# A change to a kernel

A Trainium2 kernel in raw Bass. Each change is traced through the code before it is run; then its result is given, and at the end why.

## The inputs

From the reference program:

~~~python
D_MODEL = 1024
BATCH = 1
SEQ = 512
DEPTH = 1
DEC_BATCH = 8
DEC_SEQ = 4
PAST_LEN = 2048
PAGE_SIZE = 128
EPS = 1e-6
N_MEM = 256
POOL_WINDOWS = (2, 4, 8, 16)
POOL_GROUP = 128
POOL_WIDTH = POOL_GROUP * len(POOL_WINDOWS)
POOL_HIST = max(POOL_WINDOWS) - 1
MLA_HEADS = 8
Q_LORA = 384
KV_LORA = 256
QK_NOPE = 64
QK_ROPE = 32
V_HEAD = 64
ROPE_BASE = 10000.0
ATTN_BLOCK = 128
X_HEADS = 4
X_HEAD_DIM = 128
X_WIDTH = X_HEADS * X_HEAD_DIM
N_BRANCH = 3
SPLITS = (POOL_WIDTH, Q_LORA, KV_LORA, QK_ROPE, X_WIDTH)
IN_WIDTH = sum(SPLITS) + N_BRANCH * D_MODEL
PEER_HEADS = 8
N_KEYS = 128
N_EXPERTS = N_KEYS * N_KEYS
PEER_QDIM = 256
PEER_HALF = PEER_QDIM // 2
PEER_TOPK = 16
PEER_CHUNK = 128
kernel_name = 'pool_mla_memory_peer_hybrid_step'
~~~

The reference program's inputs, by name, type and shape:

~~~text
x_prompt: float32 [1, 512, 1024]
x_sample: float32 [8, 4, 1024]
cache_kv_latent: float32 [1, 160, 128, 256]
cache_k_rope: float32 [1, 160, 128, 32]
state_pool: float32 [1, 8, 15, 512]
cache_mem_k: float32 [1, 8, 256, 4, 128]
cache_mem_v: float32 [1, 8, 256, 4, 128]
page_table: int32 [8, 16]
mem_prompt: float32 [1, 256, 1024]
attn_norm: float32 [1, 1024]
w_in: float32 [1, 1024, 4768]
q_norm: float32 [1, 384]
kv_norm: float32 [1, 256]
w_q_up: float32 [1, 384, 8, 96]
w_uk: float32 [1, 256, 8, 64]
w_uv: float32 [1, 256, 8, 64]
w_pool_grp: float32 [1, 4, 128, 128]
pool_scale: float32 [1, 512]
mem_norm: float32 [1, 1024]
w_mem_k: float32 [1, 1024, 4, 128]
w_mem_v: float32 [1, 1024, 4, 128]
w_pool_out: float32 [1, 512, 1024]
w_mla_out: float32 [1, 512, 1024]
w_x_out: float32 [1, 512, 1024]
w_o: float32 [1, 1024, 1024]
ffn_norm: float32 [1, 1024]
w_peer_q: float32 [1, 1024, 8, 256]
peer_k1: float32 [1, 128, 128]
peer_k2: float32 [1, 128, 128]
peer_u: float32 [1, 16384, 1024]
peer_v: float32 [1, 16384, 1024]
final_norm: float32 [1024]
~~~

## The kernel

This version passes the check below. Parts that the changes do not touch are left out, as marked.

~~~python
from contextlib import ExitStack
import concourse.bass as bass
from concourse import mybir
from concourse.bass import DynSlice, IndirectOffsetOnAxis
ALU = mybir.AluOpType
ACT = mybir.ActivationFunctionType
F32 = mybir.dt.float32
U32 = mybir.dt.uint32
AX_X = mybir.AxisListType.X
P = 128
D = 1024
DK = D // P
EPS = 1e-6
NS = 32
# ... lines 15 to 19 left out
TILES = 1 + SEQ // P
# ... lines 21 to 32 left out
EH, NKEY, TOPK = 8, 128, 16
RING = 14
QUADS = P // 4
QJ = 2 * EH
# ... lines 37 to 51 left out
def stream_units():
    for j, (what, c, w) in enumerate(STREAM):
# ... lines 54 to 56 left out
        elif what in ("u", "qx"):
# ... lines 58 to 91 left out
def hybrid_step(nc, x_prompt, x_sample, cache_lat, cache_kr, state_pool, cache_mk, cache_mv, page_table,
# ... lines 93 to 96 left out
    with ExitStack() as ctx:
        sem = lambda name: ctx.enter_context(nc.semaphore(name))
        ARENA = 207 * 1024
        arena = ctx.enter_context(nc.sbuf_tensor("arena", [P, ARENA // 4], F32))
        bank = ctx.enter_context(nc.psum_tensor("bank", [P, 8, 512], F32))
# ... lines 102 to 167 left out
        psum_b = at(167, [SEQ + HIST])
        ssum_a = at(169.25, [NB, HIST + TS])
        ssum_b = at(170, [NB, HIST + TS])
        pages = at(115.75, [2 * 4, PGRP, LATW])
        wukT = at(45.5, [H, KL])
        qrot = at(52, [NB, H, TS])
        qlat = at(56, [2, NB, H, TS])
        latT = at(164, [2, 2, 512])
        krpT = at(172, [2, 512])
        scor = at(176, [2080])
        prob = at(184.25, [2080])
        probT = at(60, [17, NS])
        olat = at(203.5, [KL])
        olatT = at(54, [2, H, NB, TS])
        osmp = at(58, [512])
        smem = at(115.75, [4, 2, 2, 512])
        smT = at(147.75, [XH, MEM])
        sms = at(151.75, [XH, MEM])
        smpT = at(155.75, [XH, 2, TS])
        smo = at(156, [512])
        kT = at(170, [H, SEQ])
        vtm = at(158, [4, 512])
        mkT = at(166, [XH, MEM])
        prb = at(142, [3, 512])
        prbT = at(148, [2, 4, P])
        otm = at(152, [2, 512])
        wmg = at(62.5, [2, 3, 12, P])
        mgT = at(98.5, [DK, NT])
        sig = at(115.5, [2, 2, HALF])
        mtmp = at(119.75, [2, HALF])
        wo = at(122, [DK, D])
        hall = at(167, [TILES, D])
        hn = at(187, [TILES, D])
        hnT = at(20, [DK, NT])
        wpq = [at(37, [DK, P]), at(41, [DK, P]), at(6, [DK, P])]
        qp = at(45, [2, NT])
        keysT = at(49.25, [2, P])
        keys = at(50.25, [2, P])
        ring = [at(61 + 4 * i, [D]) for i in range(8)] + [at(133 + 4 * i, [D]) for i in range(RING - 8)]
        zw = at(93, [P, NS])
        sc_0 = at(157, [QJ, NKEY])
# ... lines 209 to 214 stand in the diff
        gates = at(4.75, [2, P])
        act_a = at(18, [2, P])
        act_g = at(2, [P])
        wts = at(2.5, [P])
        blockT = at(3.0, [NS])
        cand = at(56.5, [2, 256])
        onehot = at(58.5, [32, 16])
        val = at(51.25, [4, 16])
        vix = at(51.5, [4, 16], U32)
        vixf = at(51.75, [4, 16])
        top, top0 = at(52.0, [2, 16]), at(52.125, [2, 16])
        sel = at(52.25, [2, 16], U32)
        sela = at(52.375, [2, 16], U32)
        selb = at(52.5, [2, 16], U32)
        selaf = at(52.625, [2, 16])
        selbf = at(52.75, [2, 16])
        e1 = at(52.875, [2, 16])
        e2 = at(53.0, [2, 16])
        gexp = at(53.125, [2, 16])
        gs2 = at(53.25, [8])
        gr2 = at(53.375, [8])
        ld_const, ld_gain, ld_w, ld_state = sem("ld_const"), sem("ld_gain"), sem("ld_w"), sem("ld_state")
        zeroed = sem("zeroed")
        ld_x = [sem(f"ld_x{i}") for i in range(3)]
        sqrt_done, xs_done, xT_mm, xT_ev = map(sem, ("sqrt_done", "xs_done", "xT_mm", "xT_ev"))
        ld_ring = [sem(f"ld_ring{i}") for i in range(WRING)]
        st_mm, st_ev = sem("st_mm"), sem("st_ev")
        rstd_read, q_sqrt, q_norm_done, kr_done, c_mm, c_ev_d, c_ev_a = map(
            sem, ("rstd_read", "q_sqrt", "q_norm_done", "kr_done", "c_mm", "c_ev_d", "c_ev_a"))
        qu_mm, qu_ev, qu_rope, qt_mm, qt_ev = map(sem, ("qu_mm", "qu_ev", "qu_rope", "qt_mm", "qt_ev"))
        hi_mm, hi_ev, uo_mm, uo_ev, pool_d, pool_mm, pool_ev = map(
            sem, ("hi_mm", "hi_ev", "uo_mm", "uo_ev", "pool_d", "pool_mm", "pool_ev"))
        ld_pool = sem("ld_pool")
        uk_mm, uk_ev, ql_mm, ql_ev = map(sem, ("uk_mm", "uk_ev", "ql_mm", "ql_ev"))
        ld_page = [sem(f"ld_page{i}") for i in range(8)]
        pt_mm, pt_ev, pt_ed, ps_mm, ps_ev, ps_max, ps_exp, pp_mm, pp_ev, pv_free, pv_mm, pv_ev, po_mm, po_ev = map(
            sem, ("pt_mm", "pt_ev", "pt_ed", "ps_mm", "ps_ev", "ps_max", "ps_exp", "pp_mm", "pp_ev", "pv_free",
                  "pv_mm", "pv_ev", "po_mm", "po_ev"))
        so_mm, so_ev, sot_mm, sot_ev = map(sem, ("so_mm", "so_ev", "sot_mm", "sot_ev"))
        ld_sm0 = 16 * PGRP * NB // 2
        (mt_mm, mt_ev, ms_mm, ms_max, ms_exp, mp_mm, mp_ev, mo_mm, mo_ev, mx_mm, mx_ev) = map(
            sem, ("mt_mm", "mt_ev", "ms_mm", "ms_max", "ms_exp", "mp_mm", "mp_ev", "mo_mm", "mo_ev",
                  "mx_mm", "mx_ev"))
        kv_mm, kv_ev, krk_done = sem("kv_mm"), sem("kv_ev"), sem("krk_done")
        (at_mm, at_max, at_exp, at_tm, at_te, at_pv, at_oe, at_xm, at_xe) = map(
            sem, ("at_mm", "at_max", "at_exp", "at_tm", "at_te", "at_pv", "at_oe", "at_xm", "at_xe"))
        ld_mg = [sem(f"ld_mg{i}") for i in range(2)]
        mg_mm, mg_sig, mg_ev = sem("mg_mm"), sem("mg_sig"), sem("mg_ev")
        ld_wo, wo_mm, wo_ev = sem("ld_wo"), sem("wo_mm"), sem("wo_ev")
        hn_rep, h_sqrt, h_norm, hT_mm, hT_ev = map(sem, ("hn_rep", "h_sqrt", "h_norm", "hT_mm", "hT_ev"))
        ld_keys, key_mm, key_ev = sem("ld_keys"), sem("key_mm"), sem("key_ev")
        ld_pq = [sem(f"ld_pq{i}") for i in range(3)]
        pq_mm, pq_ev, sc_mm, sc_ev = map(sem, ("pq_mm", "pq_ev", "sc_mm", "sc_ev"))
        land = [sem(f"land{i}") for i in range(RING)]
        land0 = [16 * PGRP * NB // 2 if i < 8 else 0 for i in range(RING)]
        (tk_gap, tk_exp, id_next, idt_mm, idt_ev, gelu_done, w_done, wt_mm, z_zero, z_done, u_free, v_free,
         acc_free, hs_zero, ld_hs) = map(sem, (
# ... lines 272 to 277 stand in the diff
        block = ctx.enter_context(nc.Block())
        @block.sync
        def _(sp):
            n_store = 0
            def store(dst, src):
                nonlocal n_store
                n_store += 1
                sp.dma_start(dst, src).then_inc(stored, 16)
            def load_x(i):
                if i >= 3:
                    sp.wait_ge(xT_mm, 2 * (i - 2))
                dst = xin[:, i % 3]
                if i == 0:
                    sp.dma_start(dst[0:NS], x_sample.rearrange("b t d -> (b t) d")).then_inc(ld_x[0], 16)
                elif i < TILES:
                    sp.dma_start(dst, x_prompt[0, (i - 1) * P:i * P]).then_inc(ld_x[i % 3], 16)
                else:
                    m = i - TILES
                    sp.dma_start(dst, mem_prompt[0, m * P:(m + 1) * P]).then_inc(ld_x[i % 3], 16)
            def load_stream(j):
                what, c, w = STREAM[j]
                if j >= WRING:
                    last = max(n for n, u in enumerate(UNITS) if u[0] == j - WRING)
                    sp.wait_ge(st_mm, last + 1)
                if what in ("qkv", "u", "qx"):
                    c += {"qkv": OFF_CQ, "u": OFF_U, "qx": OFF_QX}[what]
                    src = w_in[0][:, c:c + w]
                else:
                    src = (w_mem_k if what == "mk" else w_mem_v)[0].rearrange("d h e -> d (h e)")[:, c:c + w]
                sp.dma_start(wring[:, j % WRING, :, 0:w], src.rearrange("(k p) n -> p k n", p=P)).then_inc(
                    ld_ring[j % WRING], 16)
            sp.dma_start(ident[:], c_ident.rearrange("a p n -> p a n")).then_inc(ld_const, 16)
            sp.dma_start(gattn[:], attn_norm[0].rearrange("(k p) -> p k", p=P), allow_slow_non_contiguous=True).then_inc(ld_const, 16)
            sp.dma_start(gmem[:], mem_norm[0].rearrange("(k p) -> p k", p=P), allow_slow_non_contiguous=True).then_inc(ld_const, 16)
            for i in range(3):
                load_x(i)
            load_stream(0)
            load_stream(1)
            for i in range(3, 7):
                load_x(i)
# ... lines 318 to 399 left out
            for i in range(2 * QJ):
                if i >= 3:
                    sp.wait_ge(pq_mm, i - 2)
                sp.dma_start(wpq[i % 3], wq[:, :, i % QJ]).then_inc(ld_pq[i % 3], 16)
            sp.wait_ge(pq_mm, 2 * QJ)
            sp.dma_start(gfin[:], final_norm.rearrange("(a d) -> a d", a=1).to_broadcast([P, D])).then_inc(ld_gain, 16)
            sp.wait_ge(hs_zero, 1)
            sp.wait_ge(wo_ev, 2 * TILES)
            for j in range(4):
                sp.dma_start(hs[32 * j:32 * j + 8], hall[8 * j:8 * j + 8, TILES - 1]).then_inc(ld_hs, 16)
            for p in range(TILES - 1):
                sp.wait_ge(f_out, p + 1)
                sp.dma_start(y_p[0, p * P:(p + 1) * P], hn[:, p]).then_inc(st_y, 16)
            sp.wait_ge(f_out, TILES)
            ys = y_s.rearrange("b t d -> (b t) d")
            for j in range(4):
                sp.dma_start(ys[8 * j:8 * j + 8], hn[32 * j:32 * j + 8, TILES - 1]).then_inc(st_y, 16)
# ... lines 417 to 421 left out
        def _(pool):
# ... lines 423 to 440 left out
            def gather(s, table, ix):
                pool.indirect_dma_start(out=ring[s % RING], out_offset=None, in_=table[0],
                                        in_offset=IndirectOffsetOnAxis(ap=ix, axis=0)).then_inc(land[s % RING], 16)
            for s, (kind, p, n) in enumerate(ORDER):
                if s == 8:
                    pool.wait_ge(wo_ev, 2 * TILES)
                    pool.memset(zw[:], 0.0).then_inc(z_zero, 1)
                if s >= RING:
                    was, pp, pn = ORDER[s - RING]
# ... lines 450 to 463 left out
        def _(pe):
# ... lines 465 to 482 left out
            def stream(n):
# ... lines 484 to 493 left out
                elif what in ("u", "qx"):
# ... lines 495 to 719 left out
            def prompt_kv(n):
# ... lines 721 to 726 left out
                elif n < 10:
# ... lines 728 to 820 left out
            def resid(i):
                t = (i + 1) % TILES
                for c in range(2):
                    n = 2 * i + c
                    if n >= 4:
                        pe.wait_ge(wo_ev, n - 3)
                    sum_k(bank[0:rows(t), n % 4], lambda k: mgT[:, k, cols(t)],
                          lambda k: wo[:, k, c * 512:(c + 1) * 512], DK).then_inc(wo_mm, 1)
            def turn_h(i):
                r = rows((i + 1) % TILES)
                pe.wait_ge(h_norm, i + 1)
            def turn_h(i):
                r = rows((i + 1) % TILES)
                pe.wait_ge(h_norm, i + 1)
                for c in range(2):
# ... lines 836 to 838 left out
                    for k in range(4):
                        last = turn(bank[:, 4 + n % 2, k * P:k * P + r], hn[0:r, i, (4 * c + k) * P:(4 * c + k + 1) * P], r)
                    last.then_inc(hT_mm, 1)
            def first_queries(q):
# ... lines 843 to 845 left out
                for a in range(4):
                    j = 4 * q + a
                    pe.wait_ge(ld_pq[j % 3], 16 * (j // 3 + 1))
                    sum_k(bank[:, 6, a * P:(a + 1) * P], lambda k: wpq[j % 3][:, k], lambda k: hnT[:, k, pcols(0)],
                          DK).then_inc(pq_mm, 1)
# ... lines 851 to 870 left out
            first_queries(1)
            resid(3)
            first_scores(1)
            turn_h(2)
            first_queries(2)
            resid(4)
            first_scores(2)
            turn_h(3)
            turn_h(4)
            first_queries(3)
            first_scores(3)
            def queries(j):
                i = QJ + j
                pe.wait_ge(ld_pq[i % 3], 16 * (i // 3 + 1))
                pe.wait_ge(pq_ev, 4 + max(j - 1, 0))
                sum_k(bank[:, 4 + j % 2, 0:REST], lambda k: wpq[i % 3][:, k], lambda k: hnT[:, k, P:NT],
                      DK).then_inc(pq_mm, 1)
            def key_scores(j):
                pe.wait_ge(pq_ev, 4 + j + 1)
                pe.wait_ge(sc_ev, 4 + j)
                for t in range(3):
                    pe.matmul(bank[:, 6, t * P:(t + 1) * P], qp[:, j % 2, t * P:(t + 1) * P], keysT[:, j % 2],
                              start=True, stop=True)
                pe.matmul(bank[0:NS, 7, 0:P], qp[:, j % 2, 3 * P:REST], keysT[:, j % 2], start=True,
                          stop=True).then_inc(sc_mm, 1)
            pe.wait_ge(hT_ev, 2 * TILES)
            for j in range(QJ + 1):
                if j < QJ:
                    queries(j)
                if j >= 1:
                    key_scores(j - 1)
            def turn_ids(p):
                pe.wait_ge(id_next, 4 * p + 4)
                if p >= 1:
                    pe.wait_ge(idt_ev, p)
                turn(bank[:, 4, 0:P], idF[:, p % 2], P).then_inc(idt_mm, 1)
            def turn_weights(p):
                pe.wait_ge(w_done, p + 1)
                if p >= 1:
                    pe.wait_ge(z_done, p)
# ... lines 911 to 918 stand in the diff
                    for s in at_slot:
# ... lines 920 to 926 stand in the diff
            turn_ids(0)
            pe.wait_ge(wo_ev, 2 * TILES)
            for p in range(TILES):
                if p < TILES - 1:
                    if p >= 1:
                        turn_ids(p)
                    turn_weights(p)
                weigh(p)
        @block.scalar
        def _(act):
            chain = 0
            def link(ins):
                nonlocal chain
                chain += 1
                ins.then_inc(act_chain, 1)
                act.wait_ge(act_chain, chain)
            def copy(dst, src, scale=1.0):
                return act.activation(dst, src, ACT.Copy, scale=scale)
            def root_mean(r, col, src, width):
                link(act.activation(junk[0:r, 0:width], src, ACT.Square, accum_out=ss[0:r, col:col + 1]))
                return act.activation(std[0:r, col:col + 1], ss[0:r, col:col + 1], ACT.Sqrt, scale=1.0 / width,
                                      bias=eps[0:r])
            act.wait_ge(zeroed, 5)
            def squares(i):
                act.wait_ge(ld_x[i % 3], 16 * (i // 3 + 1))
                r = NS if i == 0 else P
                root_mean(r, i, xin[0:r, i % 3], D).then_inc(sqrt_done, 1)
            def stream_out(n):
                j, what, c, w, m = UNITS[n]
                act.wait_ge(st_mm, n + 1)
                b = 4 + n % 4
                if what == "qkv":
                    last = copy(cqkv[0:rows(m), m, c:c + w], bank[0:rows(m), b, 0:w])
                elif what == "qx":
                    last = copy(qxT[:, c, m * HALF:(m + 1) * HALF], bank[:, b, 0:HALF])
                elif what == "u":
                    if m == 0:
                        copy(uS[:, c, :, HIST:HIST + TS], bank[:, b, 0:NS].rearrange("p (b t) -> p b t", t=TS))
                        copy(unew[:, c], bank[:, b, 0:NS])
                        last = copy(uP[:, c, HIST:HIST + HALF - NS], bank[:, b, NS:HALF])
                    else:
                        last = copy(uP[:, c, HIST + HALF - NS:HIST + SEQ], bank[:, b, 0:HALF])
                else:
                    last = copy(mkv[:, 0 if what == "mk" else 1, m, c:c + w], bank[:, b, 0:w])
# ... lines 971 to 987 left out
            def out_c(t):
# ... lines 989 to 991 left out
                copy(cT[:, :, cols(t)], bank[:, b, 0:2 * P].rearrange("p (k r) -> p k r", k=2)[:, :, 0:r])
                copy(krT[NOPE:QD, cols(t)], bank[NOPE:QD, b, 2 * P:2 * P + r]).then_inc(c_ev_a, 1)
# ... lines 994 to 999 left out
            for t in range(TILES + 1):
                if t < TILES:
# ... lines 1002 to 1004 left out
                    for c in range(2):
                        n = 2 * t + c
                        act.wait_ge(qu_mm, n + 1)
                        copy(qtm[0:r, t % 2, c * 384:(c + 1) * 384], bank[0:r, 4 + n % 4, 0:384]).then_inc(qu_ev, 1)
                if t >= 1:
                    r = rows(t - 1)
                    for c in range(2):
                        n = 2 * (t - 1) + c
                        act.wait_ge(qt_mm, n + 1)
                        copy(qT[0:QD, 4 * c:4 * c + 4, cols(t - 1)],
                             bank[0:QD, n % 4].rearrange("p (k r) -> p k r", k=4)[:, :, 0:r]).then_inc(qt_ev, 1)
            act.wait_ge(hi_mm, 1)
            for g in range(PG):
                last = copy(uS[:, g, :, 0:HIST], bank[:, 0, g * P:g * P + NB * HIST].rearrange("p (b t) -> p b t", b=NB))
            last.then_inc(hi_ev, 1)
            for n in range(4):
                act.wait_ge(uk_mm, n + 1)
                copy(wukT[0:NOPE, 2 * n:2 * n + 2].rearrange("p a b -> p (a b)"), bank[0:NOPE, n]).then_inc(uk_ev, 1)
            act.wait_ge(ql_mm, 1)
            for c in range(2):
                src = bank[:, 4].rearrange("p (h c b t) -> p c b h t", h=H, c=2, b=NB)[:, c]
                copy(qlat[:, c], src).then_inc(ql_ev, 1)
# ... lines 1027 to 1030 left out
            def turn_out(n):
# ... lines 1032 to 1034 left out
                copy(latT[:, n % 2, 0], bank[:, 0]).then_inc(pt_ev, 1)
            def score_out(b, g):
# ... lines 1037 to 1039 left out
                copy(scor[0:NS, g * 512:g * 512 + w], bank[0:NS, 3 + m % 2, 0:w]).then_inc(ps_ev, 1)
# ... lines 1041 to 1063 left out
            copy(moT[:, :, 0:NS], bank[:, 4, 0:4 * NS].rearrange("p (c n) -> p c n", c=4)).then_inc(sot_ev, 1)
            def mem_keys_out(b):
                if b >= 1:
                    act.wait_ge(ms_mm, b)
                for i in range(2):
                    act.wait_ge(mt_mm, 2 * b + i + 1)
                    copy(smT[:, 2 * i:2 * i + 2].rearrange("p a b -> p (a b)"), bank[:, i]).then_inc(mt_ev, 1)
            def prompt_kv_out(n):
# ... lines 1072 to 1074 left out
                elif n < 10:
# ... lines 1076 to 1078 left out
                copy(dst, bank[0:r, 4]).then_inc(kv_ev, 1)
            mem_keys_out(0)
            for b in range(NB + 2):
# ... lines 1082 to 1095 left out
                if b >= 2:
                    act.wait_ge(mx_mm, b - 1)
                    copy(xoT[:, :, (b - 2) * TS:(b - 1) * TS], bank[:, 7, 0:4 * TS].rearrange("p (c n) -> p c n", c=4)).then_inc(
                        mx_ev, 1)
            for u in range(len(ATT) + 6):
# ... lines 1101 to 1108 left out
                if 2 <= u <= len(ATT) + 1:
# ... lines 1110 to 1113 left out
                    copy(prbT[:, u % 2, 0:L // P].rearrange("p a b -> p (a b)"),
                         bank[:, 3 + u % 2, 0:L]).then_inc(at_te, 1)
                for g, (kind, q, _, end) in enumerate(GROUPS):
                    if u - 5 == end:
                        act.wait_ge(at_xm, g + 1)
                        dst = moT if kind == "mla" else xoT
                        copy(dst[:, :, cols(q + 1)], bank[:, 7].rearrange("p (c n) -> p c n", c=4)).then_inc(at_xe, 1)
            for n in range(3 * DK):
                act.wait_ge(mg_mm, n + 1)
                if n >= 2:
                    act.wait_ge(mg_ev, n - 1)
                b = 4 * (n % 2)
                act.activation(sig[:, n % 2], bank[:, b:b + 2, 0:HALF], ACT.Sigmoid).then_inc(mg_sig, 1)
            def resid_mean(i):
                t = (i + 1) % TILES
                act.wait_ge(wo_ev, 2 * (i + 1))
                if i >= 1:
                    act.wait_ge(h_norm, i)
                root_mean(rows(t), 0, hall[0:rows(t), i], D).then_inc(h_sqrt, 1)
            def turn_h_out(i):
                r = rows((i + 1) % TILES)
                for c in range(2):
                    n = 2 * i + c
                    act.wait_ge(hT_mm, n + 1)
                    copy(hnT[:, 4 * c:4 * c + 4, pcols(i)],
                         bank[:, 4 + n % 2].rearrange("p (k r) -> p k r", k=4)[:, :, 0:r]).then_inc(hT_ev, 1)
            def first_queries_out(q):
                act.wait_ge(pq_mm, 4 * (q + 1))
                if q >= 2:
                    act.wait_ge(sc_mm, q - 1)
                copy(qp[:, q % 2, 0:4 * P], bank[:, 6]).then_inc(pq_ev, 1)
            def first_scores_out(q):
                act.wait_ge(sc_mm, q + 1)
                copy(sc_0[:, 4 * q:4 * q + 4].rearrange("p a b -> p (a b)"), bank[:, 7]).then_inc(sc_ev, 1)
            def query_out(j):
                act.wait_ge(pq_mm, QJ + j + 1)
                act.wait_ge(sc_mm, 4 + j - 1)
                copy(qp[:, j % 2, 0:REST], bank[:, 4 + j % 2, 0:REST]).then_inc(pq_ev, 1)
            def scores_out(j):
                act.wait_ge(sc_mm, 4 + j + 1)
                q = j // 4
                copy(sc_r[:, :, j], bank[:, 6, 0:3 * P].rearrange("p (t k) -> p t k", k=P))
                copy(sc_s[32 * q:32 * q + 32, j % 4], bank[0:NS, 7, 0:P]).then_inc(sc_ev, 1)
            def picked_exp(n):
                act.wait_ge(tk_gap, n + 1)
                act.activation(gexp[:], top[:], ACT.Exp).then_inc(tk_exp, 1)
            def gelu(p):
                w = P if p < TILES - 1 else NS
                act.wait_ge(u_free, u_count(p, w - 1))
# ... lines 1163 to 1168 stand in the diff
                    act.wait_ge(z_zero, 1)
                else:
                    act.wait_ge(v_free, QUADS * p)
                w = 32 if p < TILES - 1 else 8
                dst = zw.rearrange("p (j i) c -> p j (i c)", j=4)[:, :, 0:33 * w - 32:33]
                src = bank[:, 5, 0:P] if p < TILES - 1 else blockT[:]
                copy(dst, src.rearrange("p (j i) -> p j i", j=4)).then_inc(z_done, 1)
            def final_mean(p):
                act.wait_ge(acc_free, p + 1)
                if p >= 1:
                    act.wait_ge(f_out, p)
                src = hall[:, p] if p < TILES - 1 else hs[:]
                root_mean(P, 0, src, D).then_inc(f_sqrt, 1)
            resid_mean(0)
            act.wait_ge(key_mm, 1)
            copy(keysT.rearrange("p a b -> p (a b)"), bank[:, 7, 0:2 * P]).then_inc(key_ev, 1)
            turn_h_out(0)
            first_queries_out(0)
            resid_mean(1)
            first_scores_out(0)
            resid_mean(2)
            turn_h_out(1)
            first_queries_out(1)
            picked_exp(0)
            resid_mean(3)
            first_scores_out(1)
            turn_h_out(2)
# ... lines 1196 to 1201 stand in the diff
            first_scores_out(3)
            picked_exp(1)
            for j in range(QJ + 1):
                if j < QJ:
                    query_out(j)
                if j >= 1:
                    scores_out(j - 1)
                if j == 8:
# ... lines 1210 to 1229 stand in the diff
            def link(ins):
                nonlocal chain
                chain += 1
                ins.then_inc(dve_chain, 1)
                dve.wait_ge(dve_chain, chain)
            tt, ts, stt = dve.tensor_tensor, dve.tensor_scalar, dve.scalar_tensor_tensor
            dve.wait_ge(zeroed, 5)
            dve.wait_ge(ld_const, 48)
            def scale_x(i):
                r = NS if i == 0 else P
                dve.wait_ge(sqrt_done, i + 1)
                link(dve.reciprocal(rstd[0:r, i:i + 1], std[0:r, i:i + 1]))
                ts(xin[0:r, i % 3], xin[0:r, i % 3], rstd[0:r, i:i + 1], None, ALU.mult).then_inc(xs_done, 1)
            def out_x(i):
                r = NS if i == 0 else P
                for c in range(2):
                    n = 2 * i + c
                    dve.wait_ge(xT_mm, n + 1)
                    src = bank[:, n % 4].rearrange("p (k r) -> p k r", k=4)[:, :, 0:r]
                    g = (gattn if i < TILES else gmem)[:, 4 * c:4 * c + 4].unsqueeze(2).to_broadcast([P, 4, r])
                    dst = xnT[:, 4 * c:4 * c + 4, cols(i)] if i < TILES else \
                        mnT[:, 4 * c:4 * c + 4, (i - TILES) * P:(i - TILES + 1) * P]
                    tt(dst, src, g, ALU.mult).then_inc(xT_ev, 1)
            for i in range(8):
                if i < 7:
                    scale_x(i)
                if i >= 1:
                    out_x(i - 1)
            dve.wait_ge(ld_gain, 16 * 10)
            for t in range(TILES):
                r = rows(t)
                dve.wait_ge(q_sqrt, 2 * t + 1)
                dve.reciprocal(rstd[0:r, 0:1], std[0:r, 0:1]).then_inc(rstd_read, 1)
                dve.wait_ge(rstd_read, 2 * t + 1)
                ts(cqkv[0:r, t, 0:QL], cqkv[0:r, t, 0:QL], rstd[0:r, 0:1], None, ALU.mult).then_inc(q_norm_done, 1)
                dve.wait_ge(q_sqrt, 2 * t + 2)
                dve.reciprocal(rstd[0:r, 1:2], std[0:r, 0:1]).then_inc(rstd_read, 1)
                dve.wait_ge(rstd_read, 2 * t + 2)
                stt(cqkv[0:r, t, QL:QL + KL], cqkv[0:r, t, QL:QL + KL], rstd[0:r, 1:2], gkv[0:r], ALU.mult,
                    ALU.mult).then_inc(q_norm_done, 1)
            def rope(dst, src, cos, sin, ta, tb):
                half = ROPE // 2
                x1, x2 = src[..., 0:half], src[..., half:ROPE]
                tt(ta[..., 0:half], x1, cos, ALU.mult)
                tt(ta[..., half:ROPE], x2, cos, ALU.mult)
                tt(tb[..., 0:half], x2, sin, ALU.mult)
                link(tt(tb[..., half:ROPE], x1, sin, ALU.mult))
                tt(dst[..., 0:half], ta[..., 0:half], tb[..., 0:half], ALU.subtract)
                return tt(dst[..., half:ROPE], ta[..., half:ROPE], tb[..., half:ROPE], ALU.add)
            rope(krp[:, :, NOPE:QD], cqkv[:, :, QL + KL:QL + KL + ROPE], trig[:, :, 0:16], trig[:, :, 16:32],
                 rot_a[:, 0:TILES], rot_b[:, 0:TILES]).then_inc(kr_done, 1)
            for t in range(TILES):
# ... lines 1282 to 1284 left out
                tt(qnT[:, :, cols(t)], src, gq.unsqueeze(2).to_broadcast([P, 3, r]), ALU.mult).then_inc(c_ev_d, 1)
# ... lines 1286 to 1300 left out
            for g in range(PG):
# ... lines 1302 to 1305 left out
                for step in range(g + 1):
# ... lines 1307 to 1309 left out
                    tt(dP[:, lo:n], sP[:, lo:n], sP[:, lo - sh:n - sh], ALU.add)
                    link(tt(dS[:, :, lo:], sS[:, :, lo:], sS[:, :, lo - sh:HIST + TS - sh], ALU.add))
                    sP, sS = dP, dS
                link(tt(sP[:, HIST:HIST + 16], sP[:, HIST:HIST + 16], cntfix[:, g], ALU.mult))
                stt(dT[:, g, NS:NT], sP[:, HIST:n], 1.0 / w, uP[:, g, HIST:n], ALU.mult, ALU.subtract)
                stt(dT[:, g, 0:NS].rearrange("p (b t) -> p b t", b=NB), sS[:, :, HIST:], 1.0 / w,
                    uS[:, g, :, HIST:], ALU.mult, ALU.subtract).then_inc(pool_d, 1)
# ... lines 1317 to 1326 left out
            def largest(b):
                dve.wait_ge(ps_ev, 5 * (b + 1))
                new = scor[0:NS, PAGES * PAGE:PAGES * PAGE + NS]
                link(tt(new, new, smask[0:NS, b], ALU.add))
                link(dve.reduce_max(smx0[0:NS, b:b + 1], scor[0:NS], AX_X))
                ts(smx[0:NS, b:b + 1], smx0[0:NS, b:b + 1], -MLA_SCALE, None, ALU.mult).then_inc(ps_max, 1)
            for b in range(NB + 1):
# ... lines 1334 to 1350 left out
                if b >= 1:
                    link(dve.reciprocal(srec[0:NS, a:a + 1], ssum[0:NS, a:a + 1]))
                    dve.wait_ge(pv_mm, a + 1)
                    ts(olat[0:NS], bank[0:NS, 7, 0:KL], srec[0:NS, a:a + 1], None, ALU.mult).then_inc(pv_ev, 1)
# ... lines 1355 to 1360 left out
            for b in range(NB + 1):
                if b < NB:
# ... lines 1363 to 1366 left out
                    ts(mmx[0:TS], mmx0[0:TS], -MEM_SCALE, None, ALU.mult).then_inc(ms_max, 1)
                if b >= 1:
# ... lines 1369 to 1379 left out
                    tt(smo[0:TS].rearrange("p (h e) -> p h e", h=XH), bank[0:TS, 6].rearrange("p (h e) -> p h e", h=XH),
                       mrec[0:TS].unsqueeze(2).to_broadcast([TS, XH, XD]), ALU.mult).then_inc(mo_ev, 1)
            for u in range(len(ATT) + 4):
                if u < len(ATT):
                    kind, q, h, L = ATT[u]
                    dve.wait_ge(at_mm, u + 1)
                    if kind == "mla":
                        d = bank[:, u % 3, L - P:L]
                        link(tt(d, d, causal[:], ALU.add))
                    link(dve.reduce_max(nmax0[:, u:u + 1], bank[:, u % 3, 0:L], AX_X))
                    ts(nmax[:, u:u + 1], nmax0[:, u:u + 1], -(MLA_SCALE if kind == "mla" else MEM_SCALE), None,
                       ALU.mult).then_inc(at_max, 1)
                for g, (kind, q, first, end) in enumerate(GROUPS):
                    if u - 4 == end:
# ... lines 1394 to 1399 left out
                        tt(otm[:, g % 2].rearrange("p (h e) -> p h e", h=n),
                           bank[:, 5 + g % 2].rearrange("p (h e) -> p h e", h=n),
                           rinv[:, first:end + 1].unsqueeze(2).to_broadcast([P, n, 512 // n]), ALU.mult).then_inc(at_oe, 1)
            for n in range(3 * DK):
# ... lines 1404 to 1407 left out
                if i == 0:
                    if f == 0:
                        dve.wait_ge(st_lat, 16 * 4)
                    tt(out, sig[:, n % 2], bank[:, b:b + 2, 0:HALF], ALU.mult).then_inc(mg_ev, 1)
                    dve.wait_ge(mg_ev, n + 1)
                else:
                    link(tt(mtmp[:], sig[:, n % 2], bank[:, b:b + 2, 0:HALF], ALU.mult))
                    tt(out, out, mtmp[:], ALU.add).then_inc(mg_ev, 1)
# ... lines 1416 to 1419 left out
            def resid(i):
                r = rows((i + 1) % TILES)
                for c in range(2):
# ... lines 1423 to 1425 left out
                    tt(part, part, bank[0:r, n % 4], ALU.add).then_inc(wo_ev, 1)
                dve.wait_ge(h_sqrt, i + 1)
                link(dve.reciprocal(rstd[0:r, i:i + 1], std[0:r, 0:1]))
                stt(hn[0:r, i], hall[0:r, i], rstd[0:r, i:i + 1], gffn[0:r], ALU.mult, ALU.mult).then_inc(h_norm, 1)
# ... lines 1430 to 1437 left out
            def pick_sides(n):
# ... lines 1439 to 1441 left out
                    src = sc_0[:, 4 * q:4 * q + 4]
                elif p < TILES - 1:
                    dve.wait_ge(sc_ev, 4 + 4 * q + 4)
                    src = sc_r[:, p - 1, 4 * q:4 * q + 4]
                else:
                    dve.wait_ge(sc_ev, 4 + QJ)
                    src = sc_s
                for a in range(4):
                    top16(val[:, a], vix[:, a], src[:, a])
                step(dve.tensor_copy(vixf[:], vix[:]))
            def pick_pairs(n):
                p, q = n // 4, n % 4
                for h in range(2):
                    step(tt(cand[:, h].rearrange("p (a b) -> p a b", a=16), val[:, 2 * h].unsqueeze(2).to_broadcast([P, 16, 16]),
                            val[:, 2 * h + 1].unsqueeze(1).to_broadcast([P, 16, 16]), ALU.add))
                for h in range(2):
                    top16(top0[:, h], sel[:, h], cand[:, h])
                tt(top[:], top0[:], top0[:, :, 0:1].to_broadcast([P, 2, 16]), ALU.subtract).then_inc(tk_gap, 1)
                ts(sela[:], sel[:], 4, None, ALU.logical_shift_right)
                step(ts(selb[:], sel[:], 15, None, ALU.bitwise_and))
                dve.tensor_copy(selaf[:], sela[:])
                step(dve.tensor_copy(selbf[:], selb[:]))
                for side, pos, dst in ((0, selaf, e1), (1, selbf, e2)):
                    step(tt(onehot[:], pos.rearrange("p a b -> p (a b)").unsqueeze(2).to_broadcast([P, 32, 16]),
                            iota16.unsqueeze(1).to_broadcast([P, 32, 16]), ALU.is_equal))
                    for h in range(2):
                        part = onehot[:, 16 * h:16 * h + 16]
                        last = tt(part, part, vixf[:, 2 * h + side].unsqueeze(1).to_broadcast([P, 16, 16]), ALU.mult)
                    step(last)
                    step(dve.reduce_sum(dst.rearrange("p a b -> p (a b)"), onehot[:], AX_X))
                mine = slice(32 * q, 32 * q + 32)
                stt(idF[:, p % 2, mine].rearrange("p (a b) -> p a b", a=2), e1[:], float(NKEY), e2[:], ALU.mult, ALU.add)
                stt(idU[:, p % 2, mine].rearrange("p (a b) -> p a b", a=2), e1[:], float(NKEY), e2[:], ALU.mult,
                    ALU.add).then_inc(id_next, 1)
                dve.wait_ge(tk_exp, n + 1)
                step(dve.reduce_sum(gs2[:, 0:2], gexp[:], AX_X))
                step(dve.reciprocal(gr2[:, 0:2], gs2[:, 0:2]))
                step(tt(gates[:, p % 2, mine].rearrange("p (a b) -> p a b", a=2), gexp[:],
                        gr2[:, 0:2].unsqueeze(2).to_broadcast([P, 2, 16]), ALU.mult))
            def pick(n):
# ... lines 1482 to 1491 stand in the diff
                    dve.wait_ge(idt_mm, p + 1)
                    dve.tensor_copy(idT[:, p % 2], bank[:, 4, 0:P]).then_inc(idt_ev, 1)
                else:
                    step(dve.transpose(blockT[:], idF[:, p % 2, 0:NS]))
                    dve.tensor_copy(idT[:, p % 2, 0:NS], blockT[:]).then_inc(idt_ev, 1)
            def weights(p):
                w = P if p < TILES - 1 else NS
                dve.wait_ge(gelu_done, p + 1)
                if p >= 1:
                    dve.wait_ge(wt_mm, p)
                mine = tt(wts[:, 0:w], act_g[:, 0:w], gates[:, p % 2, 0:w], ALU.mult)
                if p < TILES - 1:
                    mine.then_inc(w_done, 1)
                else:
                    step(mine)
                    dve.transpose(blockT[:], wts[:, 0:NS]).then_inc(wt_mm, 1)
            def add_sum(p):
                dve.wait_ge(v_free, QUADS * (p + 1) if p < TILES - 1 else QUADS * p + NS // 4)
# ... lines 1510 to 1516 stand in the diff
                    dve.wait_ge(ld_gain, 16 * 11)
                y = hall[:, p] if p < TILES - 1 else hs
                link(dve.reciprocal(rstd[:, 8 + p:9 + p], std[:, 0:1]))
                stt(hn[:, p], y, rstd[:, 8 + p:9 + p], gfin[:], ALU.mult, ALU.mult).then_inc(f_out, 1)
            resid(0)
            resid(1)
            pick_sides(0)
            resid(2)
            pick_pairs(0)
            resid(3)
            resid(4)
            dve.wait_ge(h_norm, TILES)
            for q in range(1, 4):
# ... lines 1530 to 1571 stand in the diff
        "page_table", "mem_prompt", "attn_norm", "w_in", "q_norm", "kv_norm", "w_q_up", "w_uk", "w_uv",
        "w_pool_grp", "pool_scale", "mem_norm", "w_mem_k", "w_mem_v", "w_pool_out", "w_mla_out", "w_x_out",
        "w_o", "ffn_norm", "w_peer_q", "peer_k1", "peer_k2", "peer_u", "peer_v", "final_norm"]
_OUTS = [(1, SEQ, D), (NB, TS, D), (1, 1, SEQ, KL), (1, 1, SEQ, ROPE), (1, 1, HIST, 512),
         (1, 1, MEM, XH, XD), (1, 1, MEM, XH, XD), (1, NB, TS, KL), (1, NB, TS, ROPE), (1, NB, HIST, 512)]
def shape_constants():
    import numpy as np
    f = np.float32
    p = np.arange(P)
    fold = ((p[:, None] % NS == p[None, :]) & (p[None, :] < NS)).astype(f)
    ident = np.stack([np.eye(P, dtype=f), fold])
    causal = np.where(p[None, :] <= p[:, None], 0.0, -1.0e30).astype(f)
    row_t, col = np.arange(NS) % TS, np.arange(NS)
    smask = np.full((NS, NB, NS), -1.0e30, f)
    for b in range(NB):
        own = (col[None, :] // TS == b) & (col[None, :] % TS <= row_t[:, None])
        smask[:, b][own] = 0.0
    inv = np.power(f(10000.0), -np.arange(16, dtype=f) / f(16)).astype(f)
    pos = np.zeros((TILES, P), f)
    pos[0, :NS] = 2048 + np.arange(NS) % TS
    pos[1:] = np.arange(SEQ).reshape(TILES - 1, P)
    ang = (pos[:, :, None] * inv).astype(f)
    trig = np.ascontiguousarray(np.concatenate([np.cos(ang), np.sin(ang)], -1).astype(f).transpose(1, 0, 2))
    w = np.array([2, 4, 8, 16], f)[:, None]
    cnt = np.broadcast_to((w / np.minimum(np.arange(16, dtype=f) + 1, w)).astype(f), (P, PG, 16)).copy()
    iota = np.broadcast_to(np.arange(16, dtype=f), (P, 16)).copy()
    return {"c_ident": ident, "c_causal": causal, "c_smask": smask, "c_trig": trig,
            "c_cnt": cnt, "c_iota": iota}
def kernel(**inputs):
    import numpy as _np
    import concourse.bacc as _bacc
    from concourse import mybir as _mybir
    from concourse.bass_utils import run_bass_kernel_spmd as _run
    nc = _bacc.Bacc("TRN2", target_bir_lowering=False, num_devices=1)
    arrays, args = {}, []
    for name in _INS:
        a = _np.ascontiguousarray(inputs[name])
        arrays[f"in_{name}_dram"] = a
        args.append(nc.dram_tensor(f"in_{name}_dram", a.shape, _mybir.dt.from_np(a.dtype), kind="ExternalInput").ap())
    for name, a in shape_constants().items():
        arrays[f"in_{name}_dram"] = a
# ... lines 1613 to 1618 left out
~~~

## The check

Each version is built for the chip and then run in the instruction-level simulator with its race detector on. The run must end, and the outputs must be finite and agree with the reference within bounds. A version can fail by a data race, a semaphore race, a deadlock, NaN or inf, wrong values, a read of memory that it has not written, or a refusal by the build. The simulator fills memory that was never written with NaN and refuses most reads of bytes that still belong to an earlier tile.

## Change 1, to the kernel above

~~~diff
--- before.py
+++ after.py
@@ -209,6 +209,7 @@
         sc_r = at(109, [3, QJ, NKEY])
         sc_s = at(165, [4, NKEY])
         hs = at(20, [D])
+        h_dot = bank[:, 2:4].rearrange("p a b -> p (a b)")
         idU = at(1, [2, P], U32)
         idF = at(54.5, [2, P])
         idT = at(55.5, [2, P], U32)
@@ -272,6 +273,7 @@
             "tk_gap", "tk_exp", "id_next", "idt_mm", "idt_ev", "gelu_done", "w_done", "wt_mm", "z_zero", "z_done",
             "u_free", "v_free", "acc_free", "hs_zero", "ld_hs"))
         f_sqrt, f_out = sem("f_sqrt"), sem("f_out")
+        h_in = sem("h_in")
         st_y = sem("st_y")
         stored, st_lat, st_pool = sem("stored"), sem("st_lat"), sem("st_pool")
         dve_chain, act_chain = sem("dve_chain"), sem("act_chain")
@@ -911,8 +913,8 @@
                 turn(bank[:, 5, 0:P], wts[:], P).then_inc(wt_mm, 1)
             def weigh(p):
                 pe.wait_ge(z_done, p + 1)
-                if p >= 2:
-                    pe.wait_ge(acc_free, p - 1)
+                if p >= 1:
+                    pe.wait_ge(acc_free, p)
                 quads = QUADS if p < TILES - 1 else NS // 4
                 for i in range(quads):
                     at_slot = [PLACE["v", p, 4 * i + j] for j in range(4)]
@@ -920,7 +922,7 @@
                         pe.wait_ge(land[s % RING], land0[s % RING] + 16 * (s // RING + 1))
                     for c in range(2):
                         for j in range(4):
-                            last = pe.matmul(bank[32 * j:32 * j + 32, 2 * (p % 2) + c], zw[:, 32 * j + i],
+                            last = pe.matmul(bank[32 * j:32 * j + 32, c], zw[:, 32 * j + i],
                                              ring[at_slot[j] % RING][:, c * 512:(c + 1) * 512],
                                              start=(i == 0), stop=(i == quads - 1))
                     last.then_inc(v_free, 1)
@@ -1163,6 +1165,13 @@
                 if p >= 1:
                     act.wait_ge(w_done, p)
                 act.activation(act_g[:, 0:w], act_a[:, p % 2, 0:w], ACT.Gelu).then_inc(gelu_done, 1)
+            def load_h(p):
+                if p == 0:
+                    act.wait_ge(wo_ev, 8)
+                    act.wait_ge(h_norm, 1)
+                elif p == TILES - 1:
+                    act.wait_ge(hn_rep, 1)
+                copy(h_dot, hn[:, p]).then_inc(h_in, 1)
             def spread(p):
                 act.wait_ge(wt_mm, p + 1)
                 if p == 0:
@@ -1196,6 +1205,7 @@
             first_queries_out(2)
             resid_mean(4)
             first_scores_out(2)
+            load_h(0)
             turn_h_out(3)
             turn_h_out(4)
             first_queries_out(3)
@@ -1210,20 +1220,15 @@
                     picked_exp(2)
             picked_exp(3)
             picked_exp(4)
-            gelu(0)
-            spread(0)
-            for p in range(1, TILES - 1):
-                for q in range(4):
-                    picked_exp(4 * p + q + 1)
-                    if p >= 2 and q == 0:
-                        final_mean(p - 2)
+            for p in range(TILES):
                 gelu(p)
+                if p < TILES - 1:
+                    load_h(p + 1)
                 spread(p)
-            final_mean(TILES - 3)
-            gelu(TILES - 1)
-            spread(TILES - 1)
-            final_mean(TILES - 2)
-            final_mean(TILES - 1)
+                if p < TILES - 1:
+                    for n in range(4 * p + 4, min(4 * p + 8, 4 * TILES - 3)):
+                        picked_exp(n)
+                final_mean(p)
         @block.vector
         def _(dve):
             chain = 0
@@ -1482,10 +1487,12 @@
                 pick_sides(n)
                 pick_pairs(n)
             def products(p, k0, k1):
+                if k0 == 0:
+                    dve.wait_ge(h_in, p + 1)
                 for k in range(k0, k1):
                     s = PLACE["u", p, k]
                     dve.wait_ge(land[s % RING], land0[s % RING] + 16 * (s // RING + 1))
-                    dve.tensor_tensor_reduce(ring[s % RING], ring[s % RING], hn[:, p], 1.0, 0.0, ALU.mult, ALU.add,
+                    dve.tensor_tensor_reduce(ring[s % RING], ring[s % RING], h_dot, 1.0, 0.0, ALU.mult, ALU.add,
                                              act_a[:, p % 2, k:k + 1]).then_inc(u_free, 1)
             def ids_out(p):
                 if p < TILES - 1:
@@ -1510,7 +1517,7 @@
                 if p == TILES - 1:
                     dve.wait_ge(ld_hs, 64)
                 y = hall[:, p] if p < TILES - 1 else hs
-                tt(y, y, bank[:, 2 * (p % 2):2 * (p % 2) + 2].rearrange("p a b -> p (a b)"), ALU.add).then_inc(acc_free, 1)
+                tt(y, y, bank[:, 0:2].rearrange("p a b -> p (a b)"), ALU.add).then_inc(acc_free, 1)
             def final_out(p):
                 dve.wait_ge(f_sqrt, p + 1)
                 if p == 0:
@@ -1530,42 +1537,29 @@
                 last = dve.tensor_copy(hn[32 * q:32 * q + 32, slot(0)], hn[0:32, slot(0)])
             last.then_inc(hn_rep, 1)
             dve.wait_ge(hn_rep, 1)
-            for p in range(TILES - 1):
-                for q in range(4):
-                    pick(4 * p + q + 1)
-                    if p == 0 and q == 3:
-                        products(0, 96, 108)
-                        ids_out(0)
-                        products(0, 108, P)
-                    elif p >= 1 and p < TILES - 1 and q == 2:
-                        products(p, 64, 92)
-                        products(p, 92, 96)
-                    elif p >= 1 and q == 3:
-                        products(p, 96, 104)
-                        ids_out(p)
-                        products(p, 104, P)
-                    elif p >= 2 and q == 0:
-                        products(p, 0, 8)
-                        add_sum(p - 2)
-                        products(p, 8, 24)
-                        final_out(p - 2)
-                        products(p, 24, 32)
-                    else:
-                        products(p, 32 * q, 32 * q + 32)
+            for q in range(4):
+                if q >= 1:
+                    pick(q)
+                if q == 3:
+                    products(0, 96, 108)
+                    ids_out(0)
+                    products(0, 108, P)
+                else:
+                    products(0, 32 * q, 32 * q + 32)
+            weights(0)
+            dve.wait_ge(pq_mm, 2 * QJ)
+            dve.memset(hs[:], 1.0).then_inc(hs_zero, 1)
+            for p in range(1, TILES):
+                w = P if p < TILES - 1 else NS
+                for n in range(4 * p, min(4 * p + 4, 4 * TILES - 3)):
+                    pick(n)
+                add_sum(p - 1)
+                products(p, 0, 8)
+                ids_out(p)
+                products(p, 8, 24)
+                final_out(p - 1)
+                products(p, 24, w)
                 weights(p)
-                if p == 0:
-                    dve.wait_ge(pq_mm, 2 * QJ)
-                    dve.memset(hs[:], 1.0).then_inc(hs_zero, 1)
-            products(TILES - 1, 0, 8)
-            add_sum(TILES - 3)
-            products(TILES - 1, 8, 20)
-            ids_out(TILES - 1)
-            products(TILES - 1, 20, 24)
-            final_out(TILES - 3)
-            products(TILES - 1, 24, NS)
-            weights(TILES - 1)
-            add_sum(TILES - 2)
-            final_out(TILES - 2)
             add_sum(TILES - 1)
             final_out(TILES - 1)
 _INS = ["x_prompt", "x_sample", "cache_kv_latent", "cache_k_rope", "state_pool", "cache_mem_k", "cache_mem_v",
~~~

### Trace

1. The hunks in order.
 - Names: `h_dot` is `bank[:, 2:4]` seen as [P, 1024] fp32 (PSUM banks 2 and 3). Semaphore `h_in` is new.
 - PE `weigh`: output banks change from `2*(p%2)+c` to `c`. The wait changes from `acc_free >= p-1` for p>=2 to `acc_free >= p` for p>=1.
 - ACT: `load_h(p)` copies `hn[:, p]` to `h_dot` and increments `h_in`. `load_h(0)` is called after `first_scores_out(2)`.
 - ACT tail: `for p in range(TILES)` with `gelu(p)`, `load_h(p+1)`, `spread(p)`, four `picked_exp`, `final_mean(p)`. The context lines `picked_exp(3)` and `picked_exp(4)` stay above it.
 - DVE `products`: waits on `h_in` at k0 == 0, and reads `h_dot` instead of `hn[:, p]`.
 - DVE `add_sum`: reads banks 0 and 1.
 - DVE tail: new order of `pick`, `products`, `ids_out`, `weights`, `add_sum` and `final_out`.

2. Does `load_h(0)` overwrite residual sums still in banks 2 and 3? PE `resid(i)` uses `n % 4` with n = 0..9, so banks 2 and 3 hold n = 2, 3, 6, 7. `act.wait_ge(wo_ev, 8)` means that n = 0..7 have been added by DVE. Uses n = 8 and 9 fall in banks 0 and 1. Later PE outputs go to banks 4 to 7 (`queries`, `key_scores`, `turn_ids`, `turn_weights`, `first_queries` in 6, `first_scores_out` read from 7) and to 0 and 1 (`weigh`). The suspicion closes on `wo_ev >= 8`.

3. Who writes `hn[:, p]` before each load? `resid(i)` writes `hn[0:r, i]` and increments `h_norm`. `load_h(0)` waits for `h_norm` 1. For slots 1 to 3, ACT has already passed `act.wait_ge(h_norm, i)` with i = 4 in `resid_mean(4)`. For slot 4, the replicated rows are covered by `act.wait_ge(hn_rep, 1)`. All are written in time.

4. Can `load_h(p+1)` overwrite `h_dot` under a running product? It follows `gelu(p)`, which waits `act.wait_ge(u_free, u_count(p, w - 1))`, the product of the tile's last column. DVE then needs `h_in >= p+2` before `products(p+1, 0, ...)`. Both directions are held. No bank is shared between ACT writing 2 and 3 and PE writing 0 and 1.

5. Are the operands legal? `tensor_tensor_reduce` now has one SBUF tensor input and one PSUM tensor input. The Trainium skill's PSUM page allows a Vector instruction one tensor input from PSUM. The ACT write to PSUM is fp32, a 4-byte dtype. DVE's read across two banks has the same form as the existing `add_sum`. ACT already reads two banks in the sigmoid line, and its write is to two contiguous banks, for which no printed rule gives a refusal.

6. Is single buffering of the accumulator ordered? `weigh(1)` waits `acc_free >= 1`, from `add_sum(0)`, which waits `v_free >= 32`. `weigh(4)` waits `acc_free >= 4`, from `add_sum(3)`. `weigh(0)` starts after `pe.wait_ge(wo_ev, 2 * TILES)`, so banks 0 and 1 are empty. No race is found here.

7. The exponential handshake, counted by hand. `pick_pairs(n)` increments `tk_gap` once and then does `dve.wait_ge(tk_exp, n + 1)`. `picked_exp(n)` waits `tk_gap >= n + 1` and increments `tk_exp`. DVE before its tail: `pick_sides(0)`, `pick_pairs(0)` gives `tk_gap` = 1, answered by `picked_exp(0)` (`tk_exp` = 1).
 DVE tail, first block: q = 0 runs `products(0, 0, 32)`. q = 1 runs `pick(1)`, `tk_gap` = 2, answered by `picked_exp(1)`. q = 2 runs `pick(2)`, `tk_gap` = 3, answered by the `picked_exp(2)` under `if j == 8`. q = 3 runs `pick(3)`, `tk_gap` = 4, answered by `picked_exp(3)`. Then `products(0, 96, 108)`, `ids_out(0)`, `products(0, 108, P)`, `weights(0)`.

8. What does ACT do next? After `picked_exp(3)` stands the unchanged `picked_exp(4)`, whose line is `act.wait_ge(tk_gap, n + 1)` with n = 4, so it needs `tk_gap` = 5. Only four pairs have been picked. Question: does DVE reach `pick(4)` without ACT? In the new order `pick(4)` is the first trip of `for n in range(4 * p, ...)` at p = 1, after `weights(0)`. `weights(0)` begins with `dve.wait_ge(gelu_done, p + 1)`, that is `gelu_done >= 1`. `gelu_done` is first incremented in `gelu(0)`, the first statement of the ACT loop, behind `picked_exp(4)`.
 So ACT waits for the fifth `tk_gap`, which DVE issues only after `weights(0)`; DVE waits for `gelu_done` 1, which ACT issues only after `picked_exp(4)`. The cycle does not depend on timing.

9. Was the old order free of it? Its p = 0 trip ran `pick(4 * 0 + 3 + 1)`, `pick(4)`, at q = 3, before `weights(0)`. So `tk_gap` reached 5 before DVE needed `gelu_done`. The removed block carried that pick; the ACT line that pairs with it was kept. The new ACT loop also calls `picked_exp(4)` again: for p = 0, `range(4, 8)` starts at 4. The duplicate confirms that the context line is a leftover. Each `picked_exp` adds one to `tk_exp`, so even without the cycle the later counts would be one ahead of the intended pairing.

10. The gather ring. `ORDER` is left out. `add_sum(p-1)` now precedes `products(p, 0, 8)`, so all v rows of tile p-1 must land while no u row of tile p is consumed. If `ORDER` puts more than RING = 14 unconsumed u rows before the last v rows, the ring would also block. The deciding lines are not shown; this stays open and points to the same kind of failure.

11. `final_mean(p)` waits `acc_free >= p+1` after `picked_exp(4p+4 .. 4p+7)`. DVE at trip p+1 makes these picks and then `add_sum(p)`, so that pairing would agree apart from the surplus call. `hs_zero` comes after `weights(0)`, and the sync queue's `ld_hs` is needed only at `add_sum(4)`. Neither creates an earlier fault.

12. Weighing. The data paths of the new PSUM operand close in steps 2 to 6, so no race or illegal operand is met first. The certain fault is the cross wait of step 8: ACT at `picked_exp(4)` with `tk_gap` at 4, and DVE at `weights(0)` with `gelu_done` at 0. The possible ring block of step 10 comes later. The forecast is that the run stops in tile 0 of the expert phase with engines waiting on each other.

Verdict before the run: it deadlocks (chance of passing: 2 in 100).

### Result

The version deadlocked.

~~~text
DeadlockException: Deadlock detected!
simulate(): machine quiescent with 14 timeline(s) still parked — deadlock:
  Core 0: DVE waits for ACT, ACT waits for DVE.
  Core 0: DVE is stuck at I-16739 (TensorTensor, kernel.py:1509): gelu_done (Sem233) is 0 and must be >= 1. ACT I-14925 (Activation, kernel.py:1167) would add 1, but comes 2 instructions after I-14923, where ACT is stuck; 4 more instructions would add to it.
  Core 0: ACT is stuck at I-14923 (Activation, kernel.py:1161): tk_gap (Sem228) is 4 and must be >= 5. DVE I-16809 (TensorTensor, kern
~~~

## Trying a fix

Step 8 found this: ACT's leftover `picked_exp(4)` needs `tk_gap` 5 at 4; DVE's `weights(0)` needs `gelu_done` 1 at 0. The message ends at "kern". Removing that call cures it. Step 10's possible ring block is guarded against too: `add_sum(p - 1)` and `ids_out(p)` wait for `weigh(p - 1)`.

~~~diff
--- before.py
+++ after.py
@@ -1220,5 +1220,4 @@
                     picked_exp(2)
             picked_exp(3)
-            picked_exp(4)
             for p in range(TILES):
                 gelu(p)
@@ -1554,10 +1553,10 @@
                 for n in range(4 * p, min(4 * p + 4, 4 * TILES - 3)):
                     pick(n)
+                mid = 104 if p < TILES - 1 else 20
+                products(p, 0, mid)
+                ids_out(p)
+                products(p, mid, w)
                 add_sum(p - 1)
-                products(p, 0, 8)
-                ids_out(p)
-                products(p, 8, 24)
                 final_out(p - 1)
-                products(p, 24, w)
                 weights(p)
             add_sum(TILES - 1)
~~~

`gelu(0)` now follows `picked_exp(3)`, and the loops pair picks 4 to 16 once each. `ids_out(p)` returns to columns 104 and 20, where the passing version had it; `add_sum(p - 1)` follows the products but precedes `weights(p)`, so `weigh(p)` still gets `acc_free`. The left-out `ORDER` and pool waits remain the main risk, with a race over the PSUM copy next; a pass is more likely than not. Chance of passing: 84 in 100.

The patched version passed the check.

The run confirms that the cross wait is gone, in the simulator only: the patched version was not run on a chip. Deleting the call cures the fault. The second hunk moves `ids_out(p)` and `add_sum(p - 1)` on a guess at the left-out `ORDER`. It gives up `add_sum(p - 1)` before the tile's products. That `ids_out(p)` waits for `weigh(p - 1)` is false at p = 4, where `dve.transpose` replaces PE's turn.

## Why change 1 failed

A wait placed ahead of work that the other queue needs before it can issue the awaited increment closes a cycle. The rule follows from the code and the message.

Before the change, `pick(4 * p + q + 1)` ran `pick(4)` at p = 0, q = 3, before `weights(0)`, and that protected the ACT line.

The Trainium skill's hang page names unsatisfiable waits as a cause of hangs, so a chip would stall too (not run).

The trace in hindsight. Step 8 decided it, using step 7's count of four picks.

Step 1 says "four `picked_exp`", and step 11 repeats "`picked_exp(4p+4 .. 4p+7)`". That is true for p = 0, 1 and 2. At p = 3 `min(20, 17)` leaves n = 16 alone, and at p = 4 there is none. The pairing still holds: n = 0 to 16 makes 17 picks.

Step 10 rested on the left-out `ORDER` and stays open. The patched version runs `add_sum(p - 1)` after the products of tile p, so its pass does not show whether the order of the change would have blocked the ring. That the build accepts ACT's two-bank write, which step 5 could only infer, was already shown when change 1 reached the simulator; the chip's behaviour is not shown.

To carry over. When a pick and its exponential form a handshake and one queue is reordered, list the calls in order on both engines, unchanged context lines included. Check that each wait's increment is issued before the other engine blocks on something behind that wait.
